# A change to a kernel

A Trainium2 kernel in Tile for eight cores. Each change is traced through the code before it is run; then its result is given, and at the end why.

## The inputs

From the reference program:

~~~python
D_MODEL = 2048
BATCH = 1
SEQ = 256
DEPTH = 1
PLE_DIM = 256
SC_WIDTH = D_MODEL // 2
SC_KERNEL = 3
CF_WIDTH = D_MODEL // 2
CF_KERNEL = 31
GLA_HEADS = 4
GLA_KEY_DIM = D_MODEL // 2
GLA_VAL_DIM = D_MODEL
GLA_DK = GLA_KEY_DIM // GLA_HEADS
GLA_DV = GLA_VAL_DIM // GLA_HEADS
GLA_GATE_RANK = 16
GLA_GATE_NORMALIZER = 16.0
GLA_CHUNK = 64
D_FF = -(-8 * D_MODEL // (3 * 256)) * 256
EPS = 1e-6
IN_SPLITS = (SC_WIDTH, SC_WIDTH, SC_WIDTH,
             CF_WIDTH, CF_WIDTH,
             GLA_KEY_DIM, GLA_KEY_DIM, GLA_VAL_DIM,
             GLA_VAL_DIM, GLA_GATE_RANK,
             D_MODEL, D_MODEL, D_MODEL)
IN_COLS = sum(IN_SPLITS)
kernel_name = "hybrid_conv_conformer_gla_trunk"
_drawn_inputs = setup_float32
def setup_float32(seed: int = 0) -> dict:
    key = jax.random.key(0)
    ks = jax.random.split(key, 24)
    nrm = lambda k, shape, scale: jax.random.normal(k, shape, jnp.float32) * scale
    gain = lambda k, shape: 1.0 + 0.05 * jax.random.normal(k, shape, jnp.float32)
    L = DEPTH
    return {
        "x": nrm(ks[0], (BATCH, SEQ, D_MODEL), 1.0),
        "p": nrm(ks[1], (DEPTH, BATCH, SEQ, PLE_DIM), 1.0),
        "g_mix": gain(ks[2], (L, D_MODEL)),
        "w_in": nrm(ks[3], (L, D_MODEL, IN_COLS), D_MODEL ** -0.5),
        "sc_conv_w": nrm(ks[4], (L, SC_KERNEL, SC_WIDTH), SC_KERNEL ** -0.5),
        "sc_conv_b": nrm(ks[5], (L, SC_WIDTH), 0.01),
        "w_sc_out": nrm(ks[6], (L, SC_WIDTH, D_MODEL), SC_WIDTH ** -0.5),
        "cf_conv_w": nrm(ks[7], (L, CF_KERNEL, CF_WIDTH), CF_KERNEL ** -0.5),
        "cf_conv_b": nrm(ks[8], (L, CF_WIDTH), 0.01),
        "cf_ln_g": gain(ks[9], (L, CF_WIDTH)),
        "cf_ln_b": nrm(ks[10], (L, CF_WIDTH), 0.01),
        "w_cf_out": nrm(ks[11], (L, CF_WIDTH, D_MODEL), CF_WIDTH ** -0.5),
        "w_gla_gk": nrm(ks[12], (L, GLA_GATE_RANK, GLA_KEY_DIM), GLA_GATE_RANK ** -0.5),
        "b_gla_gk": nrm(ks[13], (L, GLA_KEY_DIM), 0.01),
        "g_gla_norm": gain(ks[14], (L, GLA_DV)),
        "w_gla_out": nrm(ks[15], (L, GLA_VAL_DIM, D_MODEL), GLA_VAL_DIM ** -0.5),
        "w_o": nrm(ks[16], (L, D_MODEL, D_MODEL), D_MODEL ** -0.5),
        "g_ffn": gain(ks[17], (L, D_MODEL)),
        "w_gate_up": nrm(ks[18], (L, D_MODEL, 2 * D_FF), D_MODEL ** -0.5),
        "w_down": nrm(ks[19], (L, D_FF, D_MODEL), D_FF ** -0.5),
        "g_ple": gain(ks[20], (L, D_MODEL)),
        "w_ple_gate": nrm(ks[21], (L, D_MODEL, D_MODEL), D_MODEL ** -0.5),
        "w_ple": nrm(ks[22], (L, PLE_DIM, D_MODEL), PLE_DIM ** -0.5),
        "g_final": gain(ks[23], (D_MODEL,)),
    }
def setup_float32(seed=0):
    import zlib
    import numpy as np
    out = dict(_drawn_inputs(seed))
    spreads = {}
    factors = {'sc_conv_b': 21.535,
     'cf_conv_b': 8.0,
     'cf_ln_g': 3.468,
     'cf_ln_b': 33.236,
     'b_gla_gk': 8.0,
     'g_gla_norm': 4.379,
     'g_ple': 30.682,
     'g_ffn': 3.052}
    for name, (base, spread) in spreads.items():
        noise = np.random.default_rng([zlib.crc32(name.encode()), seed]).standard_normal(out[name].shape)
        drawn = base * np.exp(spread * noise) if base else spread * noise
        out[name] = __import__('jax').numpy.asarray(drawn.astype(out[name].dtype))
    for name, factor in factors.items():
        out[name] = (out[name] * factor).astype(out[name].dtype)
    return out
def setup_inputs():
    return {k: jnp.asarray(v).astype(jnp.bfloat16) for k, v in setup_float32(0).items()}
~~~

## The kernel

This version passes the check below. Parts that the changes do not touch are left out, as marked.

~~~python
import numpy as np
import concourse.bass as bass
from concourse import mybir
from concourse.replica_groups import get_hbm_peer
G8 = [list(range(8))]
BF = mybir.dt.bfloat16
F32 = mybir.dt.float32
ACT = mybir.ActivationFunctionType
ALU = mybir.AluOpType
AX = mybir.AxisListType
CORES = ("core_a", "core_b", "hbm")
PAIRS = ("core_a", "core_b")
D = 2048
T = 256
P = 128
KT = D // P
EPS = 1e-6
O_SCB, O_SCC, O_SCX, O_CFA, O_CFG = 0, 1024, 2048, 3072, 4096
O_Q, O_K, O_V, O_G, O_LR = 5120, 6144, 7168, 9216, 11264
O_MA, O_MB, O_MC = 11280, 13328, 15376
SUB = 32
RD = float(D) ** -0.5
NB = T // SUB
def input_shard_spec():
    return {
        "g_ffn": (None, CORES),
        "g_ple": (None, CORES),
        "g_final": (CORES,),
        "sc_conv_w": (None, None, CORES),
        "sc_conv_b": (None, CORES),
# ... lines 31 to 45 left out
ET = mybir.EngineType
ORDER = {ET.PE, ET.DVE, ET.Activation, ET.SP}
def kernel(tc, ins, outs):
    nc = tc.nc
    out = outs[0]
    V, S, PE, GP = nc.vector, nc.scalar, nc.tensor, nc.gpsimd
    w_in = ins["w_in"]
    from contextlib import ExitStack
    with ExitStack() as st:
        cst = st.enter_context(tc.sbuf_pool(name="cst", bufs=1))
        wp = st.enter_context(tc.sbuf_pool(name="wp", bufs=1))
        ap_ = st.enter_context(tc.sbuf_pool(name="act", bufs=1))
        ps = st.enter_context(tc.psum_pool(name="ps", bufs=4))
        pt = st.enter_context(tc.psum_pool(name="pt", bufs=2))
        est = ExitStack()
        ep = est.enter_context(tc.sbuf_pool(name="early", bufs=1))
        tpool = [est.enter_context(tc.sbuf_pool(name="tmpe", bufs=8))]
        nbuf = [4, 2]
        class _TP:
            def tile(self, shape, dt, name, bufs=None):
                n_ = int(np.prod(shape[1:])) * (4 if dt == F32 else 2)
                if bufs == 1:
                    return ep.tile(shape, dt, name=name)
                tag, nb = ("f16", 8) if n_ <= 16 else ("f512", nbuf[0]) if n_ <= 512 else ("f1k", nbuf[1])
                return tpool[0].tile(shape, dt, name=name, tag=tag, bufs=nb)
        tp = _TP()
        def win_slice(off, width, k0=0, k1=KT):
            return w_in[0, k0 * P:k1 * P, bass.ds(off, width)].rearrange("(k p) c -> p k c", p=P)
        def wload(dst, src):
            nc.sync.dma_start(out=dst, in_=src)
        ident_np = np.eye(P, dtype=np.float32)
        tri_np = np.triu(np.ones((P, P), np.float32))
        itab = nc.inline_tensor(ident_np.astype(mybir.dt.np(BF)), name="itab")
        ctab = nc.inline_tensor(np.concatenate([tri_np, np.ones((P, P), np.float32)], axis=1).astype(mybir.dt.np(BF)), name="ctab")
        identb = cst.tile([P, P], BF, name="identb")
        rows1 = cst.tile([KT, P], BF, name="rows1")
        wgk = cst.tile([17, 256], BF, name="wgk")
        mask0 = cst.tile([P, 2 * P], BF, name="mask0")
        ident32 = cst.tile([P, P], F32, name="ident32")
        xe = ap_.tile([P, 4 * D], BF, name="xe")
        x_sb = xe[:, 0:2 * D].rearrange("p (h d) -> p h d", h=2)
        ms_ctx = tc.manual_schedule(engines=ORDER)
        ms_ctx.__enter__()
        S.preload_act_table_set("exp_and_others")
        pid_s = S.partition_id()
        XC = [[(0, 1024), (1024, 1536), (1536, 2048)], [(0, 1024), (1024, 2048)]]
        for h in range(2):
            for c0, c1 in XC[h]:
                (nc.sync, nc.scalar)[h].dma_start(out=x_sb[:, h, c0:c1], in_=ins["x"][0, h * P:(h + 1) * P, c0:c1])
            if h == 0:
                nc.sync.dma_start(out=identb[:], in_=itab[:])
        nc.scalar.dma_start(out=rows1[:], in_=ins["g_mix"][0, :].rearrange("(a b) -> a b", b=P))
        pid = nc.sync.partition_id()
        head = pid // 2
        onesb = cst.tile([P, P], BF, name="onesb")
        V.memset(onesb[:], 1.0)
        pid_v = V.partition_id()
        NBK = 4
        SB = T // NBK
        KW = NBK * T
        mhalf = cst.tile([P, 4], F32, name="mhalf")
        V.memset(mhalf[:], -0.5)
        Kp = ep.tile([P, 2, KW + T], BF, name="Kp")
        rows = cst.tile([64, P], BF, name="rows")
        R_ = {}
        rload = []
        n = 0
        for nm, ap in (("cf_w", ins["cf_conv_w"][0]), ("sc_w", ins["sc_conv_w"][0]), ("sc_b", ins["sc_conv_b"][:, :]),
                       ("cf_b", ins["cf_conv_b"][:, :]),
                       ("ln_g", ins["cf_ln_g"][:, :]), ("ln_b", ins["cf_ln_b"][:, :]),
                       ("gn", ins["g_gla_norm"][0, :].rearrange("(a b) -> a b", b=P)),
                       ("g_ffn", ins["g_ffn"][0, :].rearrange("(a b) -> a b", b=P)),
                       ("g_ple", ins["g_ple"][0, :].rearrange("(a b) -> a b", b=P))):
            m = ap.shape[0]
            R_[nm] = n
            rload.append((n, m, ap))
            n += m
        NR = n
        for n0, m, ap in rload[:6]:
            nc.gpsimd.dma_start(out=rows[n0:n0 + m, :], in_=ap)
        BIG = 12288
        def big(nm):
            return wp.tile([P, BIG], BF, name=nm, tag="big", bufs=5)
        def part(t, off, k, w):
            return t[:, off:off + k * w].rearrange("p (k c) -> p k c", c=w)
# ... lines 131 to 136 left out
        def load_win(dst, off):
            for k0 in (0, 8):
                wload(dst[:, k0:k0 + 8, :], win_slice(off, dst.shape[2], k0, k0 + 8))
        wload(wv[:, 0:8, 0:256], win_slice(pid * 256 + O_V, 256, 0, 8))
        wload(wv[:, :, 256:272], win_slice(O_LR, 16))
        wload(wv[:, 8:16, 0:256], win_slice(pid * 256 + O_V, 256, 8, 16))
        wload(wgk[0:16, :], ins["w_gla_gk"][0])
        wload(wgk[16:17, :], ins["b_gla_gk"][:, :])
        for n0, m, ap in rload[6:]:
            wload(rows[n0:n0 + m, :], ap)
        load_win(wqk, (pid % 2) * 1024 + head * 256 + O_Q)
        load_win(wcf, (pid % 2) * 1024 + head * 256 + O_CFA)
        load_win(wsc, (pid % 2) * 1024 + head * 256 + O_SCC)
        load_win(wscb, pid * 128 + O_SCB)
        x_own = ep.tile([P, 2, 256], BF, name="x_own")
        p_sb = cst.tile([P, 2, 256], BF, name="p_sb")
        gfin = cst.tile([P, 256], BF, name="gfin")
        w_ple = cst.tile([P, 2, 256], BF, name="w_ple")
        def load_k16(t, src):
            for k0 in (0, 8):
                wload(t[:, k0:k0 + 8, :], src[0, k0 * P:(k0 + 8) * P, :].rearrange("(k p) c -> p k c", p=P))
        def gate(dst, src):
            V.tensor_copy(dst, src)
        bg4 = big("bg4")
        wo, wpg = part(bg4, 0, KT, 256), part(bg4, 4096, KT, 256)
        HV = [(0, P), (P, T)]
        def vc(nm, i=0):
            return vec[:, R_[nm] + i:R_[nm] + i + 1]
        def rsqrt(dst, ms):
            return GP.tensor_tensor(dst, ms, mhalf[:, 0:ms.shape[1]], ALU.pow)
        def allgather(dst, src, pat, stream):
            with tc.collective(replica_groups=G8, shared_outs=[dst], sems=1, stream=stream) as cc:
                inc = cc.remote_dma_broadcast_einops(dst, src, remote_sem=cc.sems[0], repeat=pat)
                cc.wait_inc(cc.sems[0], inc, acquire=[dst])
                return cc.last_trigger
        def pairsend(dst, src, stream):
            with tc.collective(replica_groups=G8, shared_outs=[dst], sems=1, stream=stream) as cc:
                for arm in tc.SwitchCoreId([ET.Pool], n=128):
                    peer = get_hbm_peer(arm.pa)
                    cc.remote_dma(dst, src, remote_sem=cc.sems[0], pid=peer.peer_pid, routing_id=peer.peer_routing_id,
                                  dma_engine_mask=peer.peer_dma_mask)
                cc.wait_inc(cc.sems[0], 16, acquire=[dst])
        wps = pt.tile([P, P], F32, name="wps", tag="s0", bufs=1)
        for _ in range(40):
            PE.matmul(wps[:], lhsT=onesb[:], rhs=onesb[:], start=True, stop=True)
        gmix = cst.tile([P, KT], F32, name="gmix")
        hT = ep.tile([P, KT, T], BF, name="hT")
        ss = cst.tile([P, 2, 7], F32, name="ss")
        V.memset(ss[:], 0.0)
        V.memset(ss[:, :, 6:7], EPS)
        r0 = cst.tile([P, 2], F32, name="r0")
        dgr = ep.tile([P, 2, P], BF, name="dgr")
        CK = 31
        gbuf = ap_.tile([P, 2, 2112], BF, name="gbuf")
        gflat = gbuf[:].rearrange("p a b -> p (a b)")
        dgw = gflat[:, 0:CK * P].rearrange("p (k c) -> p k c", c=P)
        rsm = tp.tile([P, 2], F32, name="rsm", bufs=1)
        gm_ps = pt.tile([P, KT], BF, name="gm_ps", tag="t")
        PE.transpose(gm_ps[:], rows1[:], identb[:KT, :KT])
        def sq(h, q_):
            c0, c1 = XC[h][q_]
            cm, w_ = (c0 + c1) // 2, (c1 - c0) // 2
            V.scalar_tensor_tensor(gflat[:, 0:w_], x_sb[:, h, c0:cm], 1.0 / D, x_sb[:, h, c0:cm],
                                   ALU.mult, ALU.mult, accum_out=ss[:, h, q_ * 2:q_ * 2 + 1])
            S.activation(gflat[:, 1024:1024 + w_], x_sb[:, h, cm:c1], ACT.Square, scale=RD,
                         accum_out=ss[:, h, q_ * 2 + 1:q_ * 2 + 2])
        def rsum(h):
            V.tensor_reduce(rsm[:, h:h + 1], ss[:, h, :], AX.X, ALU.add)
            return rsqrt(r0[:, h:h + 1], rsm[:, h:h + 1])
        def diag(h):
            V.tensor_scalar(dgr[:, h, :], identb[:], r0[:, h:h + 1], None, ALU.mult)
        def trg(h, k0):
            tr = ps.tile([P, 4, P], F32, name="tr", tag="m")
            for j in range(4):
                PE.matmul(tr[:, j, :], lhsT=x_sb[:, h, (k0 + j) * P:(k0 + j + 1) * P], rhs=dgr[:, h, :],
                          start=True, stop=True)
            return tr
        def trv(h, k0, tr):
            if k0 % 8 == 0 or (h == 1 and k0 == 12):
                V.tensor_tensor(hT[:, k0:k0 + 4, h * P:(h + 1) * P], tr[:],
                                gmix[:, k0:k0 + 4].unsqueeze(2).to_broadcast([P, 4, P]), ALU.mult)
            else:
                for j in range(4):
                    S.activation(hT[:, k0 + j, h * P:(h + 1) * P], tr[:, j, :], ACT.Copy,
                                 scale=gmix[:, k0 + j:k0 + j + 1])
        sq(0, 0)
        sq(0, 1)
        sq(0, 2)
        rsum(0)
        sq(1, 0)
        diag(0)
        V.tensor_copy(gmix[:], gm_ps[:])
        trs = [trg(0, k0) for k0 in range(0, KT, 4)]
        sq(1, 1)
        pw_i = rsum(1)
        trv(0, 0, trs[0])
        diag(1)
        trv(0, 8, trs[2])
        trv(0, 4, trs[1])
        trv(0, 12, trs[3])
        with tc.issue_after(getattr(pw_i, "ins", pw_i)):
            nc.gpsimd.dma_start(out=mask0[:], in_=ctab[:])
        def colmm(dst, w, c0):
            for k in range(KT):
                PE.matmul(dst, lhsT=w[:, k, c0:c0 + P], rhs=hT[:, k, :], start=(k == 0), stop=(k == KT - 1))
        def colmm2(w):
            z = ps.tile([P, 2, T], F32, name="zp", tag="m")
            for t_ in range(2):
                colmm(z[:, t_, :], w, t_ * P)
            return z
        V.tensor_copy(ident32[:], identb[:])
        lrT = cst.tile([17, T], BF, name="lrT")
        V.memset(lrT[:], 1.0)
        vb = ep.tile([P, 2, 256], BF, name="vb")
        lrb = cst.tile([P, 2, 16], BF, name="lrb")
        def vmm(vp, h, k0, k1, c0=0, c1=272):
            for k in range(k0, k1):
                PE.matmul(vp[:, c0:c1], lhsT=hT[:, k, h * P:(h + 1) * P], rhs=wv[:, k, c0:c1],
                          start=(k == 0 and c0 == 0), stop=(k == KT - 1))
        vp = pt.tile([P, 272], F32, name="vp", tag="t")
        vmm(vp, 0, 0, 8, 0, 256)
        trs = [trg(1, k0) for k0 in range(0, KT, 4)]
        for i_, k0 in enumerate(range(0, KT, 4)):
            trv(1, k0, trs[i_])
        vmm(vp, 0, 0, 8, 256, 272)
        V.memset(Kp[:], 0.0)
        vmm(vp, 0, 8, KT)
        S.copy(lrb[:, 0, :], vp[:, 256:272])
        S.copy(vb[:, 0, :], vp[:, 0:256])
        vp = ps.tile([P, 272], F32, name="vp", tag="m")
        vmm(vp, 1, 0, KT)
        S.copy(lrb[:, 1, :], vp[:, 256:272])
        qkp = ps.tile([P, T], F32, name="qkp", tag="m")
        qkq = ps.tile([P, T], F32, name="qkq", tag="m")
        gp = pt.tile([P, 2, T], F32, name="gp", tag="t")
        lps = pt.tile([16, T], BF, name="lps", tag="t")
        for k in range(KT):
            PE.matmul(qkp[:], lhsT=wqk[:, k, 0:P], rhs=hT[:, k, :], start=(k == 0), stop=(k == KT - 1))
            if k == 2:
                for h, (a, b) in enumerate(HV):
                    PE.transpose(lps[:, a:b], lrb[:, h, :], identb[:])
                S.copy(lrT[0:16, :], lps[:])
            if k == 8:
                for t_ in range(2):
                    PE.matmul(gp[:, t_, :], lhsT=wgk[:, t_ * P:(t_ + 1) * P], rhs=lrT[:], start=True, stop=True)
        for k in range(KT):
            PE.matmul(qkq[:], lhsT=wqk[:, k, P:2 * P], rhs=hT[:, k, :], start=(k == 0), stop=(k == KT - 1))
            if k == 7:
                v_ps = pt.tile([P, 64], BF, name="v_ps", tag="t")
                PE.transpose(v_ps[:, :NR], rows[:NR, :], identb[:NR, :NR])
                vec = cst.tile([P, 64], F32, name="vec")
# ... lines 288 to 291 left out
        ab = ep.tile(F2, F32, name="ab")
        mn = ep.tile(F2, F32, name="mn")
# ... lines 294 to 301 left out
        S.copy(wgo[0:1, 0, 0:1], qkm[0:1, T:T + 1])
        load_win(wgo, pid * 256 + O_G)
        S.preload_act_table_set("exp_and_others")
        V.tensor_tensor(mn[:], mn[:], ab[:], ALU.subtract)
        rq = qk2
        pairsend(qk2[:, 1, :], qkm, "qk")
        kz = ep.tile([P, 2, T], BF, name="kz")
        zer = ep.tile([P, T], F32, name="zer")
        with tc.issue_after(getattr(pw_i, "ins", pw_i)):
            GP.memset(zer[:], 0.0)
        bcum = ep.tile(F2, F32, name="bcum")
        for t_ in range(2):
            V.tensor_tensor_scan(bcum[:, t_, :], mn[:, t_, :], zer[:], 0.0, ALU.add, ALU.add)
        b4 = bcum[:].rearrange("p t (b s) -> p (t b) s", s=SB)
        ctr = b4[:, :, SB // 2 - 1:SB // 2]
        dd = ep.tile([P, 2 * NBK, SB], F32, name="dd")
        V.tensor_tensor(dd[:], b4, ctr.to_broadcast([P, 2 * NBK, SB]), ALU.subtract)
        V.tensor_scalar(dd[:], dd[:], 960.0, -960.0, ALU.min, ALU.max)
        bc16 = cst.tile([P, 2 * NBK], F32, name="bc16")
        V.tensor_scalar(bc16[:], ctr.rearrange("p a o -> p (a o)"), 1.0 / 16, None, ALU.mult)
        PT = 19
        for c0 in range(0, PT, 4):
            c1 = min(PT, c0 + 4)
            GP.tensor_tensor(dgw[:, c0:c1, :], identb[:].unsqueeze(1).to_broadcast([P, c1 - c0, P]),
                             vec[:, R_["cf_w"] + c0:R_["cf_w"] + c1].unsqueeze(2).to_broadcast([P, c1 - c0, P]), ALU.mult)
        def pairz(w, off, nm):
            z = colmm2(w)
            buf = xe[:, off:off + 1024].rearrange("p (a f) -> p a f", a=4)
            return z, buf
        def pairgo(z, buf, nm):
            S.copy(buf[:, 0:2, :], z[:])
            pairsend(buf[:, 2:4, :].rearrange("p a f -> p (a f)"), buf[:, 0:2, :].rearrange("p a f -> p (a f)"), nm)
        par = pid_v % 2
        cfz, cf4 = pairz(wcf, 5120, "cf")
        csig = zer
        u_pad = ep.tile([P, CK - 1 + T], BF, name="u_pad")
        V.memset(u_pad[:, 0:CK - 1], 0.0)
        en = ep.tile([P, 2, NBK, SB], BF, name="en")
        S.activation(en[:].rearrange("p t b s -> p (t b s)"), dd[:].rearrange("p b s -> p (b s)"), ACT.Exp, scale=-1.0 / 16)
        eq = ep.tile(F2, BF, name="eq")
        S.activation(eq[:].rearrange("p t s -> p (t s)"), dd[:].rearrange("p b s -> p (b s)"), ACT.Exp, scale=1.0 / 16)
        pairgo(cfz, cf4, "cf")
        S.copy(wma[0:1, 0, 0:1], cf4[0:1, 1, 0:1])
        load_win(wma, pid * 256 + O_MA)
        wload(p_sb[:], ins["p"][0, 0].rearrange("(h p) c -> p h c", p=P))
        wload(gfin[:], ins["g_final"][:].unsqueeze(0).to_broadcast([P, 256]))
        wload(w_ple[:], ins["w_ple"][0].rearrange("(k p) c -> p k c", p=P))
        scz, sc4 = pairz(wsc, 6144, "sc")
        V.tensor_copy(kz[:].rearrange("p t s -> p (t s)").unsqueeze(1), rq[:, bass.ds(1 - pid_v % 2, 1), :])
        Qp = ep.tile(F2, BF, name="Qp")
        V.scalar_tensor_tensor(Qp[:].rearrange("p t s -> p (t s)").unsqueeze(1), rq[:, bass.ds(pid_v % 2, 1), :], 0.0625,
                               eq[:].rearrange("p t s -> p (t s)").unsqueeze(1), ALU.mult, ALU.mult)
        Kd = Kp[:, :, 0:NBK * (T + SB)].rearrange("p t (b j) -> p t b j", j=T + SB)
        V.tensor_tensor(Kd[:, :, :, 0:SB], kz[:].rearrange("p t (b s) -> p t b s", s=SB), en[:], ALU.mult)
        eb = ep.tile([P, 2, NBK, T], BF, name="eb")
        for B in range(1, NBK):
            w_ = B * SB
            for t_ in range(2):
                S.activation(eb[:, t_, B, :w_], bcum[:, t_, :w_], ACT.Exp, scale=-1.0 / 16,
                             bias=bc16[:, t_ * NBK + B:t_ * NBK + B + 1])
            V.tensor_tensor(Kp[:, :, B * T:B * T + w_], kz[:, :, :w_], eb[:, :, B, :w_], ALU.mult)
        S.activation(csig[:].unsqueeze(1), cf4[:, bass.ds(2 - pid_s % 2, 1), :], ACT.Tanh, scale=0.5)
        V.tensor_scalar(csig[:], csig[:], 0.5, 0.5, ALU.mult, ALU.add)
        V.tensor_tensor(u_pad[:, CK - 1:].unsqueeze(1), cf4[:, bass.ds(3 * par, 1), :], csig[:].unsqueeze(1), ALU.mult)
        va = [ep.tile([P, T], F32, name=f"va{i}") for i in range(2)]
        vtaps = list(range(PT, CK))
        def vtap(n_):
            for _ in range(n_):
                if not vtaps:
                    return
                j = vtaps.pop(0)
                a_ = va[(j - PT) % 2]
                if j - PT == 0:
                    V.tensor_scalar(a_[:], u_pad[:, j:j + T], vc("cf_w", j), vc("cf_b"), ALU.mult, ALU.add)
                elif j - PT == 1:
                    V.tensor_scalar(a_[:], u_pad[:, j:j + T], vc("cf_w", j), None, ALU.mult)
                else:
                    V.scalar_tensor_tensor(a_[:], u_pad[:, j:j + T], vc("cf_w", j), a_[:], ALU.mult, ALU.add)
        vtap(3)
        pairgo(scz, sc4, "sc")
        S.copy(wmb[0:1, 0, 0:1], sc4[0:1, 1, 0:1])
        load_win(wmb, pid * 256 + O_MB)
        wload(wmc[:, 0:8, :], win_slice(pid * 256 + O_MC, 256, 0, 8))
        P0 = ep.tile([P, T], BF, name="P0")
        P1 = ep.tile([P, P], BF, name="P1")
        s0 = pt.tile([P, T], F32, name="s0", tag="s0", bufs=1)
        s1 = pt.tile([P, P], F32, name="s1", tag="s1", bufs=1)
        for B in range(NBK):
            for t_ in range(2):
                PE.matmul(s0[:, B * SB:(B + 1) * SB], lhsT=Kp[:, t_, B * T:B * T + P],
                          rhs=Qp[:, t_, B * SB:(B + 1) * SB], start=(t_ == 0), stop=(t_ == 1))
        HB = NBK // 2
        for B in range(HB, NBK):
            for t_ in range(2):
                PE.matmul(s1[:, (B - HB) * SB:(B - HB + 1) * SB], lhsT=Kp[:, t_, B * T + P:B * T + 2 * P],
                          rhs=Qp[:, t_, B * SB:(B + 1) * SB], start=(t_ == 0), stop=(t_ == 1))
        V.scalar_tensor_tensor(P0[:], s0[:], 1e30, mask0[:], ALU.min, ALU.mult)
        V.scalar_tensor_tensor(P1[:], s1[:], 1e30, mask0[:, 0:P], ALU.min, ALU.mult)
        vtap(12)
        V.tensor_tensor(va[0][:], va[0][:], va[1][:], ALU.add)
        cv = ps.tile([P, T], F32, name="cv", tag="m")
        for j in range(PT):
            PE.matmul(cv[:], lhsT=dgw[:, j, :], rhs=u_pad[:, j:j + T], start=(j == 0), stop=(j == PT - 1))
        oT = mn
        st6 = cst.tile([P, 6], F32, name="st6")
        sqo = ep.tile(F2, BF, name="sqo")
        op_ = ps.tile(F2, F32, name="op_", tag="m")
        for e in range(2):
            PE.matmul(op_[:, e, :], lhsT=vb[:, 0, e * P:(e + 1) * P], rhs=P0[:], start=True, stop=False)
            PE.matmul(op_[:, e, P:T], lhsT=vb[:, 1, e * P:(e + 1) * P], rhs=P1[:], start=False, stop=True)
        S.copy(oT[:], op_[:])
        S.activation(sqo[:].rearrange("p e t -> p (e t)"), op_[:].rearrange("p e t -> p (e t)"), ACT.Square)
        cacc = ep.tile([P, T], F32, name="cacc")
        cb = ep.tile(F2, BF, name="cb")
        V.tensor_tensor(cacc[:], cv[:], va[0][:], ALU.add)
        S.copy(cb[:, 0, :], cacc[:])
        V.tensor_tensor(cb[:, 1, :], cacc[:], cacc[:], ALU.mult)
        bps = ps.tile([P, T], F32, name="bps", tag="m")
        colmm(bps[:], wscb, 0)
        sp = pt.tile([P, 6], F32, name="sp", tag="t")
        for h in range(2):
            for e in range(2):
                PE.matmul(sp[:, 4 + h:5 + h], lhsT=sqo[:, e, h * P:(h + 1) * P], rhs=onesb[:, 0:1], start=(e == 0), stop=(e == 1))
        gz = ps.tile([P, 2, T], F32, name="zp", tag="m")
        for k in range(KT):
            PE.matmul(gz[:, 0, :], lhsT=wgo[:, k, 0:P], rhs=hT[:, k, :], start=(k == 0), stop=(k == KT - 1))
            if k == 8:
                for h in range(2):
                    for q_ in range(2):
                        PE.matmul(sp[:, q_ * 2 + h:q_ * 2 + h + 1], lhsT=cb[:, q_, h * P:(h + 1) * P], rhs=onesb[:, 0:1], start=True, stop=True)
                V.tensor_copy(st6[:], sp[:])
        colmm(gz[:, 1, :], wgo, P)
        stg = ap_.tile([P, 8, 6], F32, name="stg")
        allgather(stg[:], st6[:], "R p f -> S p R f", "st")
        gate(wmc[0:1, 8, 0:1], st6[0:1, 0:1])
        wload(wmc[:, 8:16, :], win_slice(pid * 256 + O_MC, 256, 8, 16))
        wload(x_own[:], ins["x"][0, :, bass.ds(pid * 256, 256)].rearrange("(h p) c -> p h c", p=P))
        wload(woc[:, 0:8, :], ins["w_sc_out"][0].rearrange("(k p) c -> p k c", p=P))
        wload(woc[:, 8:16, :], ins["w_cf_out"][0].rearrange("(k p) c -> p k c", p=P))
        load_k16(wgla, ins["w_gla_out"])
        wload(wo[:, 0:8, :], ins["w_o"][0, 0:8 * P, :].rearrange("(k p) c -> p k c", p=P))
        s_pad = ep.tile([P, 2 + T], F32, name="s_pad")
        V.memset(s_pad[:, 0:2], 0.0)
        V.tensor_tensor(s_pad[:, 2:].unsqueeze(1), sc4[:, bass.ds(3 * par, 1), :], sc4[:, bass.ds(2 - par, 1), :], ALU.mult)
        sacc = tp.tile([P, T], F32, name="sacc", bufs=1)
        V.tensor_scalar(sacc[:], s_pad[:, 0:T], vc("sc_w", 0), vc("sc_b"), ALU.mult, ALU.add)
        V.scalar_tensor_tensor(sacc[:], s_pad[:, 1:1 + T], vc("sc_w", 1), sacc[:], ALU.mult, ALU.add)
        cs4 = cst.tile([P, 4], F32, name="cs4")
        V.tensor_reduce(cs4[:], stg[:, :, 0:4].rearrange("p r f -> p f r"), AX.X, ALU.add)
        mr = cst.tile([P, 6], F32, name="mr")
        mu = mr[:, 0:2]
        V.tensor_scalar(mu, cs4[:, 0:2], 1.0 / 1024, None, ALU.mult)
        mu2 = cst.tile([P, 2], F32, name="mu2")
        V.tensor_tensor(mu2[:], mu, mu, ALU.mult)
        var = cst.tile([P, 4], F32, name="var")
        V.scalar_tensor_tensor(var[:, 0:2], cs4[:, 2:4], 1.0 / 1024, mu2[:], ALU.mult, ALU.subtract)
        go2 = cst.tile([P, 2], F32, name="go2")
        V.tensor_reduce(go2[:], stg[:, bass.ds(pid_v // 2 * 2, 2), 4:6].rearrange("p r f -> p f r"), AX.X, ALU.add)
        V.tensor_scalar(var[:, 2:4], go2[:], 1.0 / 512, None, ALU.mult)
        V.tensor_scalar(var[:], var[:], EPS, None, ALU.add)
        rsqrt(mr[:, 2:6], var[:])
        V.scalar_tensor_tensor(sacc[:], s_pad[:, 2:2 + T], vc("sc_w", 2), sacc[:], ALU.mult, ALU.add)
        msg1 = [ap_.tile([P, 4, P], BF, name=f"msg1_{h}") for h in range(2)]
        for h, (a, b) in enumerate(HV):
            V.tensor_tensor(msg1[h][:, 0, :], sacc[:, a:b], bps[:, a:b], ALU.mult)
        th = ab
        S.activation(th[:].rearrange("p e t -> p (e t)"), gz[:].rearrange("p e t -> p (e t)"), ACT.Tanh, scale=0.5)
        V.tensor_scalar(th[:], th[:], 0.5, 0.5, ALU.mult, ALU.add)
        hl = tp.tile([P, 8], BF, name="hl")
        V.tensor_copy(hl[:, 0:6], mr[:])
        V.tensor_tensor(hl[:, 6:8], mr[:, 0:2], hl[:, 0:2], ALU.subtract)
        dg = dd[:].rearrange("p b s -> p (b s)").bitcast(BF).rearrange("p (n c) -> p n c", c=P)
        for i0, i1 in ((0, 4), (6, 8), (4, 6)):
            V.tensor_tensor(dg[:, i0:i1], identb[:].unsqueeze(1).to_broadcast([P, i1 - i0, P]),
                            hl[:, i0:i1].unsqueeze(2).to_broadcast([P, i1 - i0, P]), ALU.mult)
        for e in range(2):
            V.scalar_tensor_tensor(th[:, e, :], gz[:, e, :], vc("gn", e), th[:, e, :], ALU.mult, ALU.mult)
        V.tensor_tensor(oT[:], oT[:], th[:], ALU.mult)
        sm = ap_.tile([P, 3, 2, T], BF, name="sm")
        def mgate(i, mz=None, cols=slice(0, T)):
            if mz is None:
                mz = colmm2(wm[i])
            mt = tp.tile(F2, BF, name="mt")
            S.activation(mt[:].rearrange("p e t -> p (e t)"), mz[:].rearrange("p e t -> p (e t)"), ACT.Tanh, scale=0.5)
            V.tensor_scalar(sm[:, i, :, :], mt[:], 0.5, 0.5, ALU.mult, ALU.add)
        mz0 = ps.tile(F2, F32, name="mz0", tag="m")
        colmm(mz0[:, 0, :], wm[0], 0)
        dgf = dg.rearrange("p n c -> p (n c)")
        B1 = pt.tile([P, 4 * P], F32, name="B1", tag="t")
        B2 = pt.tile([P, 2 * P], F32, name="B2", tag="t")
# ... lines 492 to 498 left out
        for h, (a, b) in enumerate(HV):
            V.tensor_tensor(cacc[:, a:b], cacc[:, a:b], B1[:, a:b], ALU.subtract)
            V.tensor_tensor(cacc[:, a:b], cacc[:, a:b], B1[:, T + a:T + b], ALU.mult)
            V.tensor_scalar(cacc[:, a:b], cacc[:, a:b], vc("ln_g"), vc("ln_b"), ALU.mult, ALU.add)
            ct = tp.tile([P, P], F32, name="ct")
            S.activation(ct[:], cacc[:, a:b], ACT.Tanh, scale=0.5)
            V.tensor_tensor(msg1[h][:, 2:4, :], oT[:, :, a:b], B2[:, a:b].unsqueeze(1).to_broadcast([P, 2, P]), ALU.mult)
            V.tensor_scalar(ct[:], ct[:], 0.5, 0.5, ALU.mult, ALU.add)
            V.tensor_tensor(msg1[h][:, 1, :], cacc[:, a:b], ct[:], ALU.mult)
        mgate(0, mz0)
        y1 = []
        for h in range(2):
# ... lines 511 to 518 left out
            else:
# ... lines 520 to 522 left out
                y1.append([ev[:, :, 0:2, :], ev[:, :, 2:4, :]])
        w_gu = ins["w_gate_up"]
        bgg, bgu = big("bgg"), big("bgu")
        wgu = [part(bgg, 0, KT, 704), part(bgu, 0, KT, 704)]
        pid704 = pid * 704
        FC = 256
        def load_gu(j, i, k0, k1):
            c0, c1 = ((0, FC), (FC, 704))[j]
            wload(wgu[i][:, k0:k1, c0:c1],
                  w_gu[0, k0 * P:k1 * P, bass.ds(pid704 + i * 5632 + c0, c1 - c0)].rearrange("(k p) c -> p k c", p=P))
        gate(wo[0:1, 8, 0:1], msg1[1][0:1, 1, 0:1])
        wload(wo[:, 8:16, :], ins["w_o"][0, 8 * P:16 * P, :].rearrange("(k p) c -> p k c", p=P))
        load_gu(0, 0, 0, 8)
        mgate(1)
        xoT = cst.tile([P, 2, T], F32, name="xoT")
        pT = cst.tile([P, 2, T], BF, name="pT")
        def tr4(src, dst):
            xp = pt.tile([P, 2, T], BF, name="xp", tag="t")
            for c in range(2):
                for h in range(2):
                    PE.transpose(xp[:, c, h * P:(h + 1) * P], src[:, h, c * P:(c + 1) * P], identb[:])
            S.copy(dst[:], xp[:])
        tr4(x_own, xoT)
        def mhalf_gate(h):
            a, b = HV[h]
            mz = ps.tile([P, 2, P], F32, name="mzh", tag="m")
            for c in range(2):
                for k in range(KT):
                    PE.matmul(mz[:, c, :], lhsT=wmc[:, k, c * P:(c + 1) * P], rhs=hT[:, k, a:b], start=(k == 0), stop=(k == KT - 1))
            mt = tp.tile([P, 2, P], BF, name="mth")
            S.activation(mt[:], mz[:], ACT.Tanh, scale=0.5)
            V.tensor_scalar(sm[:, 2, :, a:b], mt[:], 0.5, 0.5, ALU.mult, ALU.add)
        mhalf_gate(0)
        g2 = []
        for h, (a, b) in enumerate(HV):
            ev = y1[h]
            msg2 = ap_.tile([P, 2, P], BF, name=f"msg2_{h}")
            t1s = []
            for c in range(2):
                cs = slice(c * P, (c + 1) * P)
                u12 = ps.tile([P, 2, P], F32, name="up", tag="m")
# ... lines 564 to 566 left out
                t1 = tp.tile([P, P], F32, name="t1")
                t2 = tp.tile([P, P], F32, name="t2")
                V.tensor_tensor(t1[:], u12[:, 0, :], sm[:, 0, c, a:b], ALU.mult)
                V.tensor_tensor(t2[:], u12[:, 1, :], sm[:, 1, c, a:b], ALU.mult)
                V.tensor_tensor(t1[:], t1[:], t2[:], ALU.add)
                t1s.append((t1, t2))
            for c in range(2):
                cs = slice(c * P, (c + 1) * P)
                t1, t2 = t1s[c]
                u3 = ps.tile([P, P], F32, name="up3", tag="m")
# ... lines 577 to 580 left out
                V.tensor_tensor(t2[:], u3[:], sm[:, 2, c, a:b], ALU.mult)
                V.tensor_tensor(msg2[:, c, :], t1[:], t2[:], ALU.add)
            ev2 = gbuf[:, h, 0:2048].rearrange("p (r f) -> p r f", r=8)
            allgather(ev2, msg2[:].rearrange("p s t -> p (s t)"), "R p f -> S p R f", f"b{h}")
# ... lines 585 to 598 left out
        x1 = lp_.tile([P, 2, T], F32, name="x1")
        class Send:
            def __init__(self, xv, gname, h, stream, half=1.0):
                self.half = half
                self.xv, self.gname, self.h, self.stream = xv, gname, h, stream
                self.msg = lp_.tile([P, 2, P], BF, name=f"msg{stream}_{h}")
                self.sq = lp_.tile([P, 2, P], BF, name=f"sq{stream}_{h}")
                self.st = lp_.tile([P, 1], F32, name=f"st{stream}_{h}")
                self.st8 = lp_.tile([P, 9], F32, name=f"st8{stream}_{h}")
                V.memset(self.st8[:, 8:9], EPS / half ** 2)
            def put(self, c, ps_=None):
                a, b = HV[self.h]
                if ps_ is None:
                    V.tensor_scalar(self.msg[:, c, :], self.xv[:, c, a:b], vc(self.gname, c), None, ALU.mult)
                S.activation(self.sq[:, c, :], self.xv[:, c, a:b], ACT.Square, scale=RD / self.half)
            def go(self, dst):
                allgather(dst, self.msg[:].rearrange("p c t -> p (c t)"), "R p f -> S p R f", f"{self.stream}{self.h}")
                return dst
            def stat(self):
                sp = pt.tile([P, 1], F32, name="sp", tag="t")
                for c in range(2):
                    PE.matmul(sp[:], lhsT=self.sq[:, c, :], rhs=onesb[:, 0:1], start=(c == 0), stop=(c == 1))
                V.tensor_copy(self.st[:], sp[:])
                allgather(self.st8[:, 0:8].unsqueeze(2), self.st[:], "R p f -> S p R f", f"s{self.stream}{self.h}")
            def rs(self):
                s8 = tp.tile([P, 1], F32, name="s8")
                V.tensor_reduce(s8[:], self.st8[:], AX.X, ALU.add)
                r = tp.tile([P, 1], F32, name="rr")
                self.pw = rsqrt(r[:], s8[:])
                return r
        def g4buf(nm):
            return lp_.tile([P, 8, 256], BF, name=nm, tag="g4", bufs=2)[:]
        def gslot(i):
            return gbuf[:, i, 0:2048].rearrange("p (r f) -> p r f", r=8)
# ... lines 633 to 636 left out
        for h, (a, b) in enumerate(HV):
            snd = Send(x1, "g_ffn", h, "c")
            for c in range(2):
                xp_ = ps.tile([P, P], F32, name="xp_", tag="m")
                for k in range(KT):
                    PE.matmul(xp_[:], lhsT=wo[:, k, c * P:(c + 1) * P], rhs=g2[h][:, k // 2, (k % 2) * P:(k % 2 + 1) * P],
                              start=(k == 0), stop=(k == KT - 1))
                V.tensor_tensor(x1[:, c, a:b], xp_[:], xoT[:, c, a:b], ALU.add)
                snd.put(c)
                if h == 0 and c == 0:
# ... lines 647 to 649 left out
            if h == 0:
                pw = lp_.tile([P, 2, 256], BF, name="pw")
                for h in range(2):
                    pp = ps.tile([P, 256], F32, name="pp", tag="m")
# ... lines 654 to 660 left out
        wrem = lp_.tile([P, KT, P], BF, name="wrem")
        R1s = [lp_.tile([P, P], F32, name=f"R1_{h}") for h in range(2)]
        def ffn_r(h):
            r1 = cs_[h].rs()
            hl = tp.tile([P, 2], BF, name="hl1")
            V.tensor_copy(hl[:, 0:1], r1[:])
            V.tensor_tensor(hl[:, 1:2], r1[:], hl[:, 0:1], ALU.subtract)
            dg = tp.tile([P, 2, P], BF, name="dg")
            V.tensor_tensor(dg[:], identb[:].unsqueeze(1).to_broadcast([P, 2, P]),
                            hl[:].unsqueeze(2).to_broadcast([P, 2, P]), ALU.mult)
            return dg
        def ffn_b(h, dg):
            bp = pt.tile([P, P], F32, name="bp", tag="t")
            for i in range(2):
                PE.matmul(bp[:], lhsT=onesb[:], rhs=dg[:, i, :], start=(i == 0), stop=(i == 1))
            S.copy(R1s[h][:], bp[:])
        dgs = {0: ffn_r(0)}
        def ffmm(fp, h, w, cs, mid=None):
            evb = g3[h]
            for k in range(KT):
                if k == 8 and mid is not None:
                    mid()
                PE.matmul(fp, lhsT=w[:, k, cs], rhs=evb[:, k // 2, (k % 2) * P:(k % 2 + 1) * P],
                          start=(k == 0), stop=(k == KT - 1))
        pm3 = lp_.tile([P, 3], F32, name="pm3")
        pm = lp_.tile([P, 2], F32, name="pm")
        V.memset(pm3[:], 1.0)
        V.memset(pm3[:, 1:2], 0.0)
        V.tensor_copy(pm[:], pm3[:, bass.ds(par, 2)])
        msg4s = [[lp_.tile([P, 2 + 2 * j, P], BF, name=f"msg4_{h}{j}") for j in range(2)] for h in range(2)]
        ev4s = [xe[:, 0:6144], lp_.tile([P, 6144], BF, name="ev4_1")[:]]
        rps = [xe[:, 6144 + 512 * h:6656 + 512 * h].rearrange("p (q t) -> p q t", q=4) for h in range(2)]
        def ffn_half(h, j):
            msg4, R1 = msg4s[h][j], R1s[h]
            ev4 = ev4s[h][:, j * 2048:2048 + j * 4096].rearrange("p (r s t) -> p r s t", r=8, s=2 + 2 * j)
            def evac(i, gsrc, usrc, np_):
                g_ = tp.tile([P, P], F32, name="g_")
                V.tensor_tensor(g_[:np_, :], gsrc, R1[:np_, :], ALU.mult)
                s_ = tp.tile([P, P], F32, name="s_")
                S.activation(s_[:np_, :], g_[:np_, :], ACT.Silu)
                u_ = tp.tile([P, P], F32, name="u_")
                if np_ == P:
                    V.tensor_tensor(u_[:], usrc, R1[:], ALU.mult)
                else:
                    S.copy(u_[0:64, :], usrc)
                    V.tensor_tensor(u_[0:64, :], u_[0:64, :], R1[0:64, :], ALU.mult)
                if np_ == P:
                    V.tensor_tensor(msg4[:, i, :], s_[:], u_[:], ALU.mult)
                else:
                    for q_ in range(2):
                        V.scalar_tensor_tensor(msg4[q_ * 64:q_ * 64 + 64, i, :], s_[0:64, :], pm[0:64, q_:q_ + 1], u_[0:64, :],
                                               ALU.mult, ALU.mult)
            def ug(i):
                FU = ps.tile([P, P], F32, name="FU", tag="m")
                ffmm(FU[:], h, wgu[1], slice((2 * j + i) * P, (2 * j + i + 1) * P),
                     (lambda: ffn_b(h, dgs[h])) if i == 0 and j == 0 else None)
                evac(i, FG[:, i, :], FU[:], P)
            FG = ps.tile([P, 3, P], F32, name="FG", tag="m")
            for i in range(2 + j):
                ffmm(FG[:, i, :], h, wgu[0], slice((2 * j + i) * P, (2 * j + i + 1) * P))
                if j == 0 and i == 0:
                    if h == 0:
                        cs_[1].stat()
                        gate(wgu[0][0:1, 8, FC:FC + 1], cs_[1].st[0:1, 0:1])
                        load_gu(1, 0, 8, 12)
                        load_gu(1, 0, 12, 16)
                        for k0 in range(0, KT, 4):
                            load_gu(1, 1, k0, k0 + 4)
            if j == 1 and h == 0:
                V.tensor_copy(wrem[:, :, 64:128], wgu[1][:, :, 640:704])
            ug(0)
            if j == 0 and h == 0:
                dgs[1] = ffn_r(1)
            ug(1)
            if j == 1:
                FR = ps.tile([P, P], F32, name="FR", tag="m")
                ffmm(FR[:], h, wrem, slice(0, P))
                evac(3, FR[0:64, :], FR[64:128, :], 64)
                ug(2)
            allgather(ev4.rearrange("p r s t -> p r (s t)"), msg4[:].rearrange("p s t -> p (s t)"),
                      "R p f -> S p R f", f"d{h}{j}")
            g4[h].append(ev4)
        g4 = [[], []]
        bgd = big("bgd")
        wdn = part(bgd, 0, 48, 256)
        wdv = ins["w_down"][0].rearrange("(r f) c -> f r c", f=704)
        def load_dn(b_):
            if b_ < 5:
                wload(wdn[:, b_ * 8:b_ * 8 + 8, :], wdv[b_ * P:b_ * P + P, :, :])
            else:
                wd2 = wdv[640:704, :, :].rearrange("f (q o) c -> o f q c", o=2)
                for o in range(2):
                    wload(wdn[o * 64:o * 64 + 64, 40:44, :], wd2[o])
        ffn_half(0, 0)
        gate(wdn[0:1, 0, 0:1], msg4s[0][0][0:1, 1, 0:1])
        for b_ in range(2):
            load_dn(b_)
        ffn_half(1, 0)
        gate(wdn[0:1, 16, 0:1], msg4s[1][0][0:1, 1, 0:1])
        load_dn(2)
        S.copy(wrem[:, :, 0:64], wgu[0][:, :, 640:704])
        ffn_half(0, 1)
        gate(wdn[0:1, 24, 0:1], msg4s[0][1][0:1, 2, 0:1])
        for b_ in range(3, 6):
            load_dn(b_)
        ffn_half(1, 1)
        gate(wpg[0:1, 0, 0:1], msg4s[1][1][0:1, 2, 0:1])
        load_k16(wpg, ins["w_ple_gate"])
        x1g = xe[:, 7168:8192].bitcast(F32).rearrange("p (c t) -> p c t", c=2)
        for c in range(2):
            V.tensor_scalar(x1g[:, c, :], x1[:, c, :], vc("g_ple", c), None, ALU.mult)
        x2 = lp_.tile([P, 2, T], F32, name="x2")
        x2s = [lp_.tile([P, 256], F32, name=f"x2s_{h}") for h in range(2)]
        def x2tr(h):
            x2t = ps.tile([P, 256], F32, name="x2t", tag="m")
            for c in range(2):
                PE.transpose(x2t[:, c * P:(c + 1) * P], x2[:, c, HV[h][0]:HV[h][1]], ident32[:])
            S.copy(x2s[h][:], x2t[:])
            V.tensor_tensor(x2s[h][:], x2s[h][:], pw[:, h, :], ALU.add)
        g5 = []
        es_ = []
        prev = None
        for h, (a, b) in enumerate(HV):
            snd = Send(x2, "g_ple", h, "e", 0.5)
            dps = [ps.tile([P, P], F32, name="dp_", tag="m") for c in range(2)]
            for j in range(2):
                if j == 1:
                    rem = g4[h][1][:, :, 3, :].rearrange("p (q o) t -> p o q t", o=2)
                    V.tensor_tensor(rps[h], rem[:, 0], rem[:, 1], ALU.add)
                for c in range(2):
                    cs = slice(c * P, (c + 1) * P)
# ... lines 792 to 802 left out
                    if j == 1:
                        V.scalar_tensor_tensor(snd.msg[:, c, :], dps[c][:], vc("g_ple", c), x1g[:, c, a:b], ALU.mult, ALU.add)
                        V.tensor_tensor(x2[:, c, a:b], dps[c][:], x1[:, c, a:b], ALU.add)
                        snd.put(c, dps[c])
            g5.append(snd.go(gslot(h)))
            es_.append(snd)
            prev = snd
        def plemm(h, gp_, c0, c1):
            for k in range(KT):
                PE.matmul(gp_, lhsT=g5[h][:, k // 2, (k % 2) * P:(k % 2 + 1) * P], rhs=wpg[:, k, c0:c1],
                          start=(k == 0), stop=(k == KT - 1))
                if h == 0 and c0 == 0 and k == 12:
                    es_[1].stat()
                    x2tr(1)
        m6 = [lp_.tile([P, 256], BF, name=f"msg6_{h}") for h in range(2)]
        s6 = [lp_.tile([P, 3], F32, name=f"s6_{h}") for h in range(2)]
        s68 = [lp_.tile([P, 8, 3], F32, name=f"s68_{h}") for h in range(2)]
        ev6s = [lp_.tile([P, 8, 256], BF, name=f"ev6_{h}", tag="g4", bufs=2) for h in range(2)]
        def ple_tanh(h, gp_, rh):
            th = tp.tile([P, gp_.shape[1]], BF, name="thp")
            S.activation(th[:], gp_, ACT.Tanh, scale=rh[:])
            return th
        def ple_x3(h, th, c0, c1):
            t = tp.tile([P, c1 - c0], BF, name="thw")
            V.tensor_tensor(t[:], th[:], pw[:, h, c0:c1], ALU.mult)
            x3 = tp.tile([P, c1 - c0], F32, name="x3")
            V.tensor_tensor(x3[:], t[:], x2s[h][:, c0:c1], ALU.add)
            return x3
        def ple_sq(h, x3, j):
            sqx = tp.tile([P, x3.shape[1]], BF, name="sqx")
            S.activation(sqx[:], x3[:], ACT.Square, scale=RD, accum_out=s6[h][:, j:j + 1])
        def ple_m6(h, x3, c0, c1):
            V.tensor_tensor(m6[h][:, c0:c1], x3[:], gfin[:, c0:c1], ALU.mult)
        r3s = [lp_.tile([P, 2], F32, name=f"r3_{h}") for h in range(2)]
        sjk = lp_.tile([P, 24], F32, name="sjk")
        def fin_r(h):
            s8 = r3s[h][:, 0:1]
            if h == 0:
                S.activation(sjk[:], s68[h][:].rearrange("p r f -> p (r f)"), ACT.Copy, accum_out=s8)
            else:
                V.tensor_reduce(s8, s68[h][:], AX.XY, ALU.add)
            rsqrt(r3s[h][:, 1:2], s8)
        def finish(h, q0, q1):
            a = HV[h][0]
            r3 = r3s[h][q0:q1, 1:2]
            eb6 = ev6s[h][:].rearrange("p r f -> p (r f)")
            ob = xe[:, 6144 * (1 - h):6144 * (1 - h) + 2048]
            V.tensor_scalar(ob[q0:q1, 0:1664], eb6[q0:q1, 0:1664], r3, None, ALU.mult)
            S.activation(ob[q0:q1, 1664:2048], eb6[q0:q1, 1664:2048], ACT.Copy, scale=r3)
            nc.sync.dma_start(out=out[0, a + q0:a + q1, :], in_=ob[q0:q1, :])
        def send6(h):
            t_ = allgather(s68[h][:], s6[h][:], "R p f -> S p R f", f"sf{h}")
            with tc.issue_after(t_.ins):
                dsts = [ev6s[h][q_ * 64:q_ * 64 + 64] for q_ in range(2)]
                with tc.collective(replica_groups=G8, shared_outs=dsts, sems=2, stream=f"f{h}") as cc:
                    incs = [cc.remote_dma_broadcast_einops(dsts[q_], m6[h][q_ * 64:q_ * 64 + 64, :], remote_sem=cc.sems[q_],
                                                           repeat="R p f -> S p R f") for q_ in range(2)]
                    for q_ in range(2):
                        cc.wait_inc(cc.sems[q_], incs[q_], acquire=[dsts[q_]])
# ... lines 862 to 864 left out
        def gate_half(h, j, rh):
            gp_ = ps.tile([P, P], F32, name="gp", tag="m")
            plemm(h, gp_[:], j * P, (j + 1) * P)
            return ple_tanh(h, gp_[:], rh)
        CH = [(0, P), (P, 2 * P)]
# ... lines 870 to 876 left out
        ple_m6(0, x3, *CH[1])
        with tc.issue_after(getattr(es_[1].pw, "ins", es_[1].pw)):
            send6(0)
        x3 = ple_x3(1, gate_half(1, 0, rh1), *CH[0])
# ... lines 881 to 895 left out
~~~

## The check

Each version is built for the chip and then run in the instruction-level simulator with its race detector on. The run must end, and the outputs must be finite and agree with the reference within bounds. A version can fail by a data race, a semaphore race, a deadlock, NaN or inf, wrong values, a read of memory that it has not written, or a refusal by the build. The simulator fills memory that was never written with NaN and refuses most reads of bytes that still belong to an earlier tile. Tile gives a tile its slot at its first write; tiles of one tag take their slots in the order in which the code first writes them, while other ready work may be reordered; a deadlock over slots is found when the kernel is built.

## Change 1, to the kernel above

~~~diff
--- before.py
+++ after.py
@@ -319,7 +319,7 @@
         V.tensor_scalar(dd[:], dd[:], 960.0, -960.0, ALU.min, ALU.max)
         bc16 = cst.tile([P, 2 * NBK], F32, name="bc16")
         V.tensor_scalar(bc16[:], ctr.rearrange("p a o -> p (a o)"), 1.0 / 16, None, ALU.mult)
-        PT = 19
+        PT, DT = 15, 26
         for c0 in range(0, PT, 4):
             c1 = min(PT, c0 + 4)
             GP.tensor_tensor(dgw[:, c0:c1, :], identb[:].unsqueeze(1).to_broadcast([P, c1 - c0, P]),
@@ -364,7 +364,7 @@
         V.tensor_scalar(csig[:], csig[:], 0.5, 0.5, ALU.mult, ALU.add)
         V.tensor_tensor(u_pad[:, CK - 1:].unsqueeze(1), cf4[:, bass.ds(3 * par, 1), :], csig[:].unsqueeze(1), ALU.mult)
         va = [ep.tile([P, T], F32, name=f"va{i}") for i in range(2)]
-        vtaps = list(range(PT, CK))
+        vtaps = list(range(PT, DT))
         def vtap(n_):
             for _ in range(n_):
                 if not vtaps:
@@ -379,6 +379,11 @@
                     V.scalar_tensor_tensor(a_[:], u_pad[:, j:j + T], vc("cf_w", j), a_[:], ALU.mult, ALU.add)
         vtap(3)
         pairgo(scz, sc4, "sc")
+        gacc = ep.tile([P, CK - DT, T], F32, name="gacc")
+        for j in range(DT, CK):
+            GP.tensor_scalar(gacc[:, j - DT, :], u_pad[:, j:j + T], vc("cf_w", j), None, ALU.mult)
+            if j > DT:
+                GP.tensor_tensor(gacc[:, 0, :], gacc[:, 0, :], gacc[:, j - DT, :], ALU.add)
         S.copy(wmb[0:1, 0, 0:1], sc4[0:1, 1, 0:1])
         load_win(wmb, pid * 256 + O_MB)
         wload(wmc[:, 0:8, :], win_slice(pid * 256 + O_MC, 256, 0, 8))
@@ -399,6 +404,7 @@
         V.scalar_tensor_tensor(P1[:], s1[:], 1e30, mask0[:, 0:P], ALU.min, ALU.mult)
         vtap(12)
         V.tensor_tensor(va[0][:], va[0][:], va[1][:], ALU.add)
+        V.tensor_tensor(va[0][:], va[0][:], gacc[:, 0, :], ALU.add)
         cv = ps.tile([P, T], F32, name="cv", tag="m")
         for j in range(PT):
             PE.matmul(cv[:], lhsT=dgw[:, j, :], rhs=u_pad[:, j:j + T], start=(j == 0), stop=(j == PT - 1))
@@ -425,7 +431,7 @@
         gz = ps.tile([P, 2, T], F32, name="zp", tag="m")
         for k in range(KT):
             PE.matmul(gz[:, 0, :], lhsT=wgo[:, k, 0:P], rhs=hT[:, k, :], start=(k == 0), stop=(k == KT - 1))
-            if k == 8:
+            if k == 13:
                 for h in range(2):
                     for q_ in range(2):
                         PE.matmul(sp[:, q_ * 2 + h:q_ * 2 + h + 1], lhsT=cb[:, q_, h * P:(h + 1) * P], rhs=onesb[:, 0:1], start=True, stop=True)
~~~

### Trace

1. Hunks in order.
   - `PT, DT = 15, 26`: PE taps drop to 0..14. `dgw` is built for 15 taps, and `cv` runs 15 matmuls.
   - `vtaps = list(range(PT, DT))`: the Vector taps become 15..25, in `va`.
   - New `gacc`, [P, 5, 256] F32 in pool `ep`, with taps 26..30 on GpSimd.
   - One more Vector add, of `gacc[:, 0, :]` into `va[0]`.
   - The `sp` statistics matmuls move from k == 8 to k == 13 inside the `gz` loop.

2. Is every tap counted once? PE takes 0..14 (15), Vector 15..25 (11) and GpSimd 26..30 (5). That is 31 = CK. The build loop `for c0 in range(0, PT, 4)` gives 0-4, 4-8, 8-12, 12-15, so every `dgw` slice the PE reads (last j = 14) is written. Coverage holds.

3. Do the Vector accumulators start properly? `vtap(3)` runs j = 15 (difference 0, `va[0]` with the bias), j = 16 (difference 1, `va[1]` fresh) and j = 17 (`va[0]` accumulates). `vtap(12)` pops 18..25, eight taps, then returns at `if not vtaps`. The last, 25, has difference 10 and lands in `va[0]`. Nothing is read before its first write.

4. GpSimd loop by hand.
   - j = 26 writes slice 0 and adds nothing.
   - j = 27 writes slice 1, then adds slice 1 into 0.
   - j = 28 does the same with slice 2.
   - j = 30 writes slice 4, reading `u_pad[:, 30:286]`. The width is 30 + 256 = 286, so it is in bounds.

   Operands are BF16 and F32 in SBUF, with a [P, 1] F32 column of `vec`; none is PSUM. `vec` comes from the transposed `rows`, and `u_pad` is filled before this by the Vector multiply with `csig`. The tile operations carry their dependencies, and each lane uses its own partition, so the Trainium skill's warning about one Pool core reading another core's partitions does not apply.

5. Could the added Vector wait on `gacc` close a cycle? GpSimd needs `u_pad` and `vec`, both earlier in Vector order. Its neighbours are the `sc` pair exchange before it and the `st` allgather after. The `sc` send needs `S.copy(buf[:, 0:2, :], z[:])`, which does not depend on the new Vector add. The `st` gather comes after it. No cycle appears in the printed lines.

6. Does moving to k == 13 disturb `sp`? Columns 4 and 5 finish their groups before the `gz` loop. Columns 0..3 are single matmuls with start and stop. A start clears has-written bits, not data, and no group is open in `sp`'s bank. `gz` uses another tile. `st6` is still copied after all six columns. This place is sound.

7. Does `gacc` fit? It adds 5 * 256 * 4 = 5120 bytes per partition, so the total is formed in bytes.
   - `wp`: 5 * 12288 * 2 = 122880.
   - `act`: `xe` 16384, `gbuf` 8448, `stg` 192, `msg1` 2048, `sm` 3072, `msg2` 1024. Sum 31168.
   - `cst`: up to `w_ple` 5136; small tiles, `lrT` and `vec` 1088; `xoT` 2048; `pT` 1024. Sum 9296.

8. `ep`, old tiles printed: `Kp` 5120, `x_own` 1024, `hT` 8192, `dgr` 512, `rsm` 8, `vb` 1024, `ab` and `mn` 4096 (F2 is in left-out lines, but the uses show [P, 2, 256]), `kz` 1024, `zer` 1024, `bcum` 2048, `dd` 2048, `u_pad` 572, `en`, `eq`, `Qp` 3072, `eb` 4096, `va` 2048, `P0` and `P1` 768, `sqo`, `cacc`, `cb` 3072, `s_pad` 1032, `sacc` 1024. Sum 41804. The temporary pool holds f512 4 * 512, f1k 2 * 1024 and f16 at least 128: 4224.

9. Old sum: 122880 + 31168 + 9296 + 41804 + 4224 = 209372, without padding. The Trainium skill's SBUF page gives 224 KiB less a 16 KiB descriptor reserve, about 208 KiB = 212992. The old version fits with at most 3620 bytes spare. The new sum is 214492, which exceeds it by 1500.

10. Can `gacc` share a slot? `ep` has `bufs=1`, and the tile's own name is its tag, so it takes its own 5120 bytes. `est` holds `ep` and `tmpe` together, while `cst`, `wp` and `act` stay open. The shrunken `dgw` is a view into `gbuf`, so four fewer taps return no space.

11. Weighing: arithmetic, order and PSUM use hold. The space total passes the usable limit on every schedule, so the build is expected to refuse the allocation. The remaining doubt is whether the builder reserves the full 16 KiB.

Verdict before the run: the build refuses it (chance of passing: 24 in 100).

### Result

The version was refused by the build.

~~~text
ValueError: Not enough space for pool "tmpe" with 4.25 kb per partition, max_allocated=0 in MemoryType.SB. There was 2.3125 kb per partition left
Pool allocated at kernel.py:72
~~~

## Trying a fix

Step 9 found it. "tmpe" asks 4.25 kb and 2.3125 kb was left, so 1.9375 kb is missing. `gacc` takes 5 kb, and without it 7.3125 kb remained. A repair that changes only `gacc` must keep it within 3.0625 kb; a sum and one reused product suffice.

~~~diff
--- before.py
+++ after.py
@@ -380,9 +380,9 @@
         vtap(3)
         pairgo(scz, sc4, "sc")
-        gacc = ep.tile([P, CK - DT, T], F32, name="gacc")
+        gacc = ep.tile([P, 2, T], F32, name="gacc")
         for j in range(DT, CK):
-            GP.tensor_scalar(gacc[:, j - DT, :], u_pad[:, j:j + T], vc("cf_w", j), None, ALU.mult)
+            GP.tensor_scalar(gacc[:, min(j - DT, 1), :], u_pad[:, j:j + T], vc("cf_w", j), None, ALU.mult)
             if j > DT:
-                GP.tensor_tensor(gacc[:, 0, :], gacc[:, 0, :], gacc[:, j - DT, :], ALU.add)
+                GP.tensor_tensor(gacc[:, 0, :], gacc[:, 0, :], gacc[:, 1, :], ALU.add)
         S.copy(wmb[0:1, 0, 0:1], sc4[0:1, 1, 0:1])
         load_win(wmb, pid * 256 + O_MB)
~~~

`gacc` shrinks to 2 kb, so 5.3125 kb is left for the 4.25 kb of "tmpe", with 1.0625 kb over. Slice 1 is rewritten for taps 28 to 30 only after the preceding add has read it, an order that Tile tracks on GpSimd. Each tap is still added once, in the same order. The remaining risk is a fault hidden behind the refusal, such as the placement of the new GpSimd work among the exchanges; it looks small. Chance of passing: 85 in 100.

The patched version passed the check.

The run confirms that the room was the fault: with two slices of `gacc` the pools fit and the values agree. It does not test the move to `k == 13` alone, and the patched version was not run on a chip. The patch cures the fault and keeps all five GpSimd taps. It gives up the separate product slices, so from tap 28 each product must wait for the add before it; a third slice would also have fitted.

## Why change 1 failed

Pools that are open together must fit in the per-partition space. The Trainium skill's SBUF page gives about 208 KiB of it as usable, and the build applies the rule when it places the pools. Before the change `ep` held no `gacc`: the Vector taps shared the two `va` tiles and the PE taps used `dgw`, a view into `gbuf`, so the temporary pool still fitted.

On a chip. The build refuses this version, so no program exists and nothing reaches a chip.

The trace in hindsight. The forecast was right, and by the real cause: steps 7 to 10 decided it.

The temporary pool's number is low, as its own "at least" and step 9's "without padding" allow. Step 8 gives the temporary pool as "4224"; with 32-byte padding the f16 slots take 8 × 32 = 256, so it is 4352, as the message says. The other sums of steps 7 to 9 that can be recounted from printed tiles hold without padding: 31168, 41804, and an overrun of 1500 on that count, against the 1984 bytes that the message implies. Step 9's bound of at most 3620 spare bytes holds as well: the message implies 3136.

Step 8's F2 and step 4's `vec` writer rest on left-out lines. The refused build could not test steps 2 to 6. The patched version keeps the same tap split, the Vector add and the move to `k == 13`, and its pass agrees with them together.

To carry over. When a change adds an SBUF tile under a new tag in a nearly full kernel, count it once for each of its `bufs`, sum in padded bytes the pools that are open together, at every moment while the tile's pool is open, and check whether the buffers that shrink are views that return no space.
